# A change to a kernel

A Trainium2 kernel in raw Bass. Each change is traced through the code before it is run; then its result is given, and at the end why.

## The inputs

From the reference program:

~~~python
D_MODEL = 1024
BATCH = 1
SEQ = 1024
DEPTH = 1
PLE_DIM = 256
ATTN_HEADS = 8
ATTN_KV_HEADS = 2
ATTN_HEAD_DIM = 64
ATTN_GROUPS = ATTN_HEADS // ATTN_KV_HEADS
WINDOW = 128
ATTN_BLOCK = 128
ROPE_THETA = 10000.0
DN_HEADS = 4
DN_HEAD_DIM = 128
DN_CONV = 4
DN_CHUNK = 64
D_FF = 4 * D_MODEL
EPS = 1e-6
ATTN_Q = ATTN_HEADS * ATTN_HEAD_DIM
ATTN_KV = ATTN_KV_HEADS * ATTN_HEAD_DIM
DN_W = DN_HEADS * DN_HEAD_DIM
MIX_WIDTH = ATTN_Q + DN_W
SPLIT_SIZES = (ATTN_Q, ATTN_KV, ATTN_KV, DN_W, DN_W, DN_W, DN_W, DN_HEADS, DN_HEADS)
D_IN = sum(SPLIT_SIZES)
CONV_CH = 3 * DN_W
D_MIX = D_MODEL
POOL_WINDOWS = (2, 4, 8, 16)
POOL_GROUPS = len(POOL_WINDOWS)
POOL_CH = 64
POOL_WIDTH = POOL_GROUPS * POOL_CH
MAX_WIN = max(POOL_WINDOWS)
HGRN_WIDTH = D_MIX - POOL_WIDTH
HGRN_HEAD_DIM = 128
HGRN_HEADS = HGRN_WIDTH // HGRN_HEAD_DIM
CHUNK = 64
D_FF_2 = 4 * D_MODEL
RMS_EPS = 1e-5
IN_WIDTH = POOL_WIDTH + 4 * HGRN_WIDTH
_drawn_inputs = setup_inputs
def setup_inputs(seed=0):
    out = dict(first_inputs(seed))
    for name, value in second_inputs(seed + 1).items():
        if name != "x":
            out[name + "_2"] = value
    return out
def setup_inputs(seed=0):
    import zlib
    import numpy as np
    out = dict(_drawn_inputs(seed))
    spreads = {}
    factors = {'norm_mix': 3.431,
     'dn_norm': 5.731,
     'sinks': 64.0,
     'norm_mlp': 8.507,
     'norm_ple': 200.0,
     'p': 6.068,
     'w_ple_gate': 8.0,
     'w_ple_proj': 6.09}
    for name, (base, spread) in spreads.items():
        noise = np.random.default_rng([zlib.crc32(name.encode()), seed]).standard_normal(out[name].shape)
        drawn = base * np.exp(spread * noise) if base else spread * noise
        out[name] = __import__('jax').numpy.asarray(drawn.astype(out[name].dtype))
    for name, factor in factors.items():
        out[name] = (out[name] * factor).astype(out[name].dtype)
    return out
~~~

## The kernel

This version passes the check below. Parts that the changes do not touch are left out, as marked.

~~~python
from contextlib import ExitStack
import numpy as np
import concourse.bass as bass
from concourse import mybir
F32 = mybir.dt.float32
F32R = mybir.dt.float32r
I32 = mybir.dt.int32
ACT = mybir.ActivationFunctionType
ALU = mybir.AluOpType
AX_X = mybir.AxisListType.X
P = 128
SEQ = 1024
D = 1024
KT = D // P
HALF = 512
# ... lines 16 to 22 left out
LEVELS = 7
# ... lines 24 to 57 left out
C_IDENT, C_ONES, C_TRI, C_DECAY, C_LEVEL = 0, P, 2 * P, 3 * P, 4 * P
C_POOLT = C_LEVEL + LEVELS * P
# ... lines 60 to 73 left out
def constants():
# ... lines 75 to 81 left out
    for n in range(LEVELS):
# ... lines 83 to 104 left out
def build(nc, w_stream, w_up, w_down, x_t, p_t, params, pool_w, consts, att_masks, rope_cos, rope_sin, h_spill, h_ops,
          out_t):
    ctx = ExitStack()
    with ctx:
# ... lines 109 to 138 left out
        w_sum = place("w_sum", [P, HALF])
# ... lines 140 to 143 left out
        B = [work[:, KT + n, :] for n in range(KT)]
        pairs = ctx.enter_context(nc.psum_tensor("pairs", [P, 2, SEQ], F32))
        mid = ctx.enter_context(nc.psum_tensor("mid", [P, 4, HALF], F32))
        mid01 = mid[:, 0:2, :].rearrange("p a b -> p (a b)")
        mid23 = mid[:, 2:4, :].rearrange("p a b -> p (a b)")
# ... lines 149 to 155 left out
        LEFT, RIGHT = slice(0, HALF), slice(HALF, SEQ)
# ... lines 157 to 168 left out
        def half_tiles(t, first):
            return [t[:, first + k // 2, (k % 2) * HALF:(k % 2 + 1) * HALF] for k in range(8 if first else 4)]
# ... lines 171 to 174 left out
        def bank(g):
            return mid[:, g % 8, :] if g % 8 < 4 else pairs[:, g % 8 // 2 - 2, (g % 2) * HALF:(g % 2 + 1) * HALF]
# ... lines 177 to 179 left out
        def up_raw(u0, z):
            return w_raw[:, (u0 + z // 2) % 2, (z % 2) * HALF:(z % 2 + 1) * HALF]
        def half_slot(w, u0, g):
            n = ((1, 0, 2, 3)[g % 4] if g < U_STEPS else (g - U_STEPS) % 4) ^ (2 * (u0 % 2))
            return w[:, n // 2, (n % 2) * HALF:(n % 2 + 1) * HALF]
# ... lines 185 to 209 left out
        norm_sums, norm_log, norm_rows = mid[:, 1, 0:QUARTER], tmp[:, 1, 0:QUARTER], mid[:, :, 0:QUARTER]
# ... lines 211 to 221 left out
        ident = cst[:, C_IDENT:C_IDENT + P]
# ... lines 223 to 235 left out
        def halves(ap, n):
            v = ap.rearrange("p (m t) -> p m t", t=2 << n)
            return v[:, :, 0:1 << n], v[:, :, 1 << n:2 << n]
        def blocks(ap, n):
            return ap.rearrange("p (m t) -> p m t", t=1 << n)
        def sem(name):
            return ctx.enter_context(nc.semaphore(name))
# ... lines 243 to 266 left out
        for name in (
# ... lines 268 to 273 left out
            "bt", "y_psum", "y", "p1_psum", "p2_psum", "t_new", "tt_new",
# ... lines 275 to 290 left out
        def bump(h, per, k):
            return h * per + k
        block = ctx.enter_context(nc.Block())
        @block.sync
        def _(sp):
# ... lines 296 to 309 left out
            def mlp(b, u0, prefetch):
                def load_up(i, z):
                    unit = w_up[b, 2 * (i - 1) + z // 2]
                    sp.dma_start(up_raw(u0, z), unit[:, (z % 2) * HALF:(z % 2 + 1) * HALF]).then_inc(quad_in[z], 16)
# ... lines 314 to 422 left out
        def _(pool):
            def split(slot, loaded, started, n):
# ... lines 425 to 430 left out
                nc.gpsimd.tensor_tensor(w_lo[:, slot, :], w_raw[:, slot, :], w_hi[:, slot, :],
                                        ALU.subtract).then_inc(w_split, 1)
# ... lines 433 to 440 left out
            def mlp(b, u0):
                for g in range(STEPS):
                    pool.wait_ge(s["part_hi"], b * STEPS + g + 1)
                    nc.gpsimd.tensor_tensor(half_slot(w_lo, u0, g), weight_source(u0, g), half_slot(w_hi, u0, g),
                                            ALU.subtract).then_inc(s["part_lo"], 1)
            units(2, U_PROJ)
            mlp(0, U_MLP1)
            for n in range(2):
                pool.wait_ge(w_hi_done, U_PROJ + n + 1)
                nc.gpsimd.tensor_tensor(w_lo[:, n, :], w_raw[:, n, :], w_hi[:, n, :],
                                        ALU.subtract).then_inc(w_split, 1)
# ... lines 452 to 455 left out
        def _(pe):
# ... lines 457 to 460 left out
            def part_of_product(unit, use, slot, pair, some, kts, col, stride, hi, lo, first=True, x_count=None,
                                passes=(0, 1, 2), enter=0, full=pair_full):
                for kt in some:
# ... lines 464 to 471 left out
                    for n in passes:
                        w, x = ((whi, hi), (whi, lo), (wlo, hi))[n]
                        for b in range(2):
                            ins = mm(pairs[:, pair, b * HALF:(b + 1) * HALF], w, x[kt][:, b * HALF:(b + 1) * HALF],
# ... lines 476 to 505 left out
            def sum_rows(out2, src, sem_out):
                for b in range(2):
                    ins = mm(out2[:, b * HALF:(b + 1) * HALF], ones, src[:, b * HALF:(b + 1) * HALF], True, True)
# ... lines 509 to 520 left out
            def transposes(dst, src, sem_out):
                for c in range(CH):
                    ins = nc.tensor.transpose(dst[:, c * P:(c + 1) * P], src[:, c * P:(c + 1) * P], ident)
# ... lines 524 to 530 left out
            def mlp(b, u0, v0, norm, split):
                def step(g, x, ready):
# ... lines 533 to 536 left out
                    for j in range(4):
                        if ready is not None:
                            pe.wait_ge(*ready(j))
                        cols = slice(j * P, (j + 1) * P)
                        mm(out, whi[:, cols], hi[:, j, :], j == 0, False)
                        mm(out, whi[:, cols], lo[:, j, :], False, False)
                        ins = mm(out, wlo[:, cols], hi[:, j, :], False, j == 3)
# ... lines 544 to 546 left out
                def bank_read(g):
# ... lines 548 to 550 left out
                    elif g == 4:
                        pe.wait_ge(s["up_y"], b * NPAIR * 4 + 4)
                    elif 0 <= old < U_STEPS:
# ... lines 554 to 558 left out
                    elif old >= U_STEPS:
# ... lines 560 to 583 left out
            for c in range(CH):
                ins = nc.tensor.transpose(mid[:, 0, c * 8:(c + 1) * 8], tmp[0:8, 0, c * P:(c + 1) * P], ident[0:8, 0:8])
# ... lines 586 to 591 left out
            mm(mid[:, 0, 256:288], tri, small[:, 32:64], True, True).then_inc(s["gcum_psum"], 1)
            att_unit(5)
            att_unit(6)
            def scores(n):
# ... lines 596 to 598 left out
                for j in range(GRP):
                    for kv in range(KVH):
                        rows, bank = slice(kv * HD, kv * HD + HD), 2 * kv + j // 2
                        ins = mm(mid[:, bank, (j % 2) * 256:(j % 2) * 256 + 256], A[j][rows, n * P:(n + 1) * P],
                                 A[4][rows, k0:k0 + 2 * P], True, True)
                ins.then_inc(s["s_psum"], 1)
            def probs_transposed(i):
# ... lines 606 to 609 left out
                elif n >= 1:
                    pe.wait_ge(s["att_out"], n)
                for kb in range(2):
                    for j in range(GRP):
                        ins = nc.tensor.transpose(pairs[:, 1, kb * HALF + j * P:kb * HALF + (j + 1) * P],
                                                  att_probs(i)[:, j, kb * P:(kb + 1) * P], ident)
                ins.then_inc(s["pt_psum"], 1)
            def values(n):
                pe.wait_ge(s["pt_ready"], KVH * (n + 1))
                for kb in range(2):
                    for kv in range(KVH):
                        v0 = (max(n - 1, 0) + kb) * P + kv * HD
                        ins = mm(pairs[kv * HD:kv * HD + HD, 1, 0:HALF], B[7][:, v0:v0 + HD],
                                 B[kv][:, kb * HALF:(kb + 1) * HALF], kb == 0, kb == 1)
                ins.then_inc(s["o_psum"], 1)
            def head0(steps):
                for step in steps:
                    k, kt = divmod(step, KT)
                    if kt == 0:
                        pe.wait_ge(evacuated, V_DN + k)
                    part_of_product(U_DN + k, V_DN + k, (U_DN + k) % 2, 0, [kt], KT, 0, P, X_HI, X_LO)
            head0(range(KT - 2))
            pe.wait_ge(s["roped"], 5)
            pe.wait_ge(s["gate_step"], 6)
            pe.wait_ge(s["v_tok"], 1)
            pe.wait_ge(evacuated, U_DN)
            scores(0)
            head0(range(KT - 2, KT))
            for n in range(CH):
                if n + 1 < CH:
                    scores(n + 1)
                head0([att_fill(n, 0)])
                probs_transposed(KVH * n)
                head0([att_fill(n, 1)])
                probs_transposed(KVH * n + 1)
                head0([att_fill(n, 2)])
                values(n)
            pe.wait_ge(s["att_out"], CH)
            def dn_head(h, nxt):
                def fill_scan(place):
                    for n in range(30 * place // (3 * CH), 30 * (place + 1) // (3 * CH)):
                        fill(22 + n // 3, passes=(n % 3,))
                def fill(*steps, passes=(0, 1, 2), all_steps=nxt):
                    steps = [step for step in steps if all_steps or step < HELD]
                    if nxt:
                        next_head(U_DN, V_DN, h, steps, passes)
                    else:
                        output_part(U_WO, V_WO, KT + 1, steps, passes)
                fill(*range(0, 8))
                pe.wait_ge(s["dn_act"], bump(h, 6, 1))
                pe.wait_ge(s["o_step"], bump(h, 2, 1))
                sum_rows(mid01, tmp[:, 0, :], s["ssum_psum"])
                fill(8, 9)
                pe.wait_ge(s["dn_act"], bump(h, 6, 2))
                sum_rows(mid23, tmp[:, 1, :], s["ssum_psum"])
                fill(10, 11, 12)
                pe.wait_ge(s["g_set"], bump(h, 2, 1))
                pe.wait_ge(s["dn_act"], bump(h, 6, 4))
                for c in range(CH):
                    ins = mm(mid01[:, c * P:(c + 1) * P], B[7][:, c * P:(c + 1) * P], tri, True, True)
                ins.then_inc(s["g_psum"], 1)
                pe.wait_ge(s["l2"], bump(h, 2, 2))
                for c in range(CH):
                    kc = A[1][:, c * P:(c + 1) * P]
                    ins = mm(mid23[:, c * P:(c + 1) * P], kc, kc, True, True)
                ins.then_inc(s["kq_psum"], 1)
                pe.wait_ge(s["dn_exp"], bump(h, 3, 1))
                pe.wait_ge(s["dn_arg"], bump(h, 2, 2))
                transposes(mid01, A[1], s["kq_psum"])
                fill(13)
                pe.wait_ge(s["kd"], bump(h, 1, 1))
                for c in range(CH):
                    ins = mm(mid01[:, c * P:(c + 1) * P], A[1][:, c * P:(c + 1) * P], A[0][:, c * P:(c + 1) * P],
                             True, True)
                ins.then_inc(s["kq_psum"], 1)
                fill(14)
                t_, tt, y = chunks(B[4]), chunks(B[5]), chunks(B[6])
                for n in range(LEVELS):
                    bt = chunks(B[7] if n % 2 == 0 else B[1])
                    for g in range(2):
                        e = 2 * n + g
                        m0, m1 = mid[:, 2 * g, :], mid[:, 2 * g + 1, :]
                        pe.wait_ge(s["bt"], bump(h, 2 * LEVELS, e + 1))
                        if n == 0:
                            pe.wait_ge(s["att"], bump(h, 1, 1))
# ... lines 695 to 701 stand in the diff
                                ins = nc.tensor.transpose(y_c, bt_c, ident)
# ... lines 703 to 708 stand in the diff
                        for g in range(2):
                            for c in range(4):
                                ins = nc.tensor.transpose(mid[:, 2 * g + 1, c * P:(c + 1) * P],
                                                          A[2][:, (4 * g + c) * P:(4 * g + c + 1) * P], ident)
                            ins.then_inc(s["vt_psum"], 1)
                    if n:
                        for g in range(2):
# ... lines 716 to 726 stand in the diff
                            ins.then_inc(s["p2_psum"], 1)
                pe.wait_ge(s["tt_new"], bump(h, 14, 14))
                pe.wait_ge(s["scaled"], bump(h, 2, 2))
                for c in range(CH):
                    cs = slice(c * P, (c + 1) * P)
                    pe.wait_ge(s["state_new"], bump(h, CH + 1, c + 1))
                    mm(mid[:, 2, 0:P], A[6][:, cs], state[:, c % 2, :], True, True).then_inc(s["scan_psum"], 1)
                    mm(mid01[:, cs], state[:, c % 2, :], A[5][:, cs], True, False)
                    fill_scan(3 * c)
                    pe.wait_ge(s["scan_sb"], bump(h, 2 * CH, 2 * c + 1))
                    mm(mid[:, 3, 0:P], B[5][:, cs], state[:, 2, :], True, True).then_inc(s["scan_psum"], 1)
                    fill_scan(3 * c + 1)
                    pe.wait_ge(s["scan_sb"], bump(h, 2 * CH, 2 * c + 2))
                    mm(mid[:, 2, P:2 * P], B[0][:, cs], state[:, 3, :], True, True).then_inc(s["scan_psum"], 1)
                    fill_scan(3 * c + 2)
                    ins = mm(mid01[:, cs], state[:, 3, :], B[3][:, cs], False, True)
                ins.then_inc(s["dn_o_psum"], 1)
                pe.wait_ge(s["o_act"], bump(h, 3, 1))
                pe.wait_ge(s["state_new"], bump(h, CH + 1, CH + 1))
                sum_rows(mid23, tmp[:, 0, :], s["o_sum_psum"])
                if not nxt:
                    fill(*range(HELD, 4 * KT), all_steps=True)
            with pe.Fori(0, DN_H - 1) as h:
                dn_head(h, True)
            dn_head(DN_H - 1, False)
            output_rest(U_WO, V_WO, KT + 1)
            mlp(0, U_MLP1, V_MLP1, 1, 2)
            pe.wait_ge(s["ple_split"], 2)
            pe.wait_ge(s["down_add"], added(0, DCH - 1, 6, 2))
            for q in range(2):
                for k in range(4):
                    m = 4 * q + k
                    product(U_PROJ + q, V_PROJ + m, (U_PROJ + q) % 2, (V_PROJ + m) % 2, 2, k * P, HALF,
                            [P_HI[:, n, :] for n in range(2)], [P_LO[:, n, :] for n in range(2)], first=k == 0)
                    if m in (2, 3, 5, 6):
                        j = (0, 2, 4, 6)[(2, 3, 5, 6).index(m)]
                        square_sum(2, j, PLE_SQ[j])
                        square_sum(2, j + 1, PLE_SQ[j + 1])
            log_rows(2)
            for m in range(KT):
                unit, use, x_count = U_PLEG + m, V_PLEG + m, 3 * KT + 1 if m == 0 else None
                proj(unit, use, unit, use, x_count=x_count)
            proj(U_POOL, V_POOL, U_POOL, V_POOL, x_count=4 * KT + 1)
            pe.wait_ge(acc_done, 5 * KT)
            sum_rows(mid01, SUM_H, s["two_sums_psum"])
            sum_rows(mid23, SUM_HG, s["two_sums_psum"])
            proj(U_POOL + 1, V_POOL + 1, U_POOL + 1, V_POOL + 1)
            for k in range(4):
                proj(U_HG + k, V_HG + k, U_HG + k, V_HG + k)
            pe.wait_ge(s["pool_w_in"], 16)
            pe.wait_ge(s["two_step"], 1)
            for j in range(2):
                pe.wait_ge(s["pool_step"], POOL_STEPS[j])
                for b in range(2):
                    ins = mm(mid[:, 2 * j + b, :], pool_w_sb[:, j * P:(j + 1) * P], B[6 + j][:, b * HALF:(b + 1) * HALF],
                             True, True)
                ins.then_inc(s["pool_psum"], 1)
            pe.wait_ge(s["pool_out"], 2)
            def hg_head(h, nxt):
                def fill(*steps, all_steps=nxt):
                    steps = [step for step in steps if all_steps or step < HELD]
                    if nxt:
                        next_head(U_HG, V_HG, h, steps)
                    else:
                        output_part(U_WO2, V_WO2, 5 * KT + 1, steps)
                fill(*range(0, 6))
                pe.wait_ge(s["hg_o_step"], bump(h, 2, 1))
                pe.wait_ge(evacuated, V_HG + h * 4 + 3)
                transposes(mid01, A[2], s["vk_psum"])
                fill(*range(6, 16))
                pe.wait_ge(s["hkd"], bump(h, 1, 1))
                transposes(mid23, B[4], s["vk_psum"])
                pe.wait_ge(s["vk_t"], bump(h, 2, 1))
                for c in range(CH):
                    ins = mm(mid01[:, c * P:(c + 1) * P], A[5][:, c * P:(c + 1) * P], B[6][:, c * P:(c + 1) * P],
                             True, True)
                ins.then_inc(s["sc_psum"], 1)
                for n in range(LEVELS):
                    pe.wait_ge(s["hx"], bump(h, 2 * LEVELS, 2 * n + 2))
                    if n == 0:
                        pe.wait_ge(s["vk_t"], bump(h, 2, 2))
                    else:
                        pe.wait_ge(s["sc"], bump(h, LEVELS + 1, n))
                    x = B[7] if n % 2 == 0 else A[7]
                    dst = mid23 if n % 2 == 0 else mid01
                    for c in range(CH):
                        xc = x[:, c * P:(c + 1) * P]
                        ins = mm(blocks(dst[:, c * 64:(c + 1) * 64], n), xc, halves(xc, n)[1], True, True)
                    ins.then_inc(s["sc_psum"], 1)
                    fill(16 + 2 * n, *([17 + 2 * n] if n < LEVELS - 1 else []))
                pe.wait_ge(s["sc"], bump(h, LEVELS + 1, LEVELS))
# ... lines 818 to 821 left out
                pe.wait_ge(s["sc"], bump(h, LEVELS + 1, LEVELS + 1))
                pe.wait_ge(s["hqb"], bump(h, 1, 1))
                for c in range(CH):
                    cs = slice(c * P, (c + 1) * P)
# ... lines 826 to 843 left out
        def _(act):
# ... lines 845 to 869 left out
            act.dma_start(B[2][:, 0:HALF], att_masks).then_inc(s["masks_in"], 16)
# ... lines 871 to 907 left out
            def block_out(n):
                act.wait_ge(s["o_psum"], n + 1)
                a(mix[:, 0:GRP, n * P:(n + 1) * P], pairs[:, 1, 0:HALF].rearrange("p (j q) -> p j q", j=GRP),
# ... lines 911 to 927 left out
            def dn_head(h, z=A[3], last=False):
# ... lines 929 to 955 left out
                for n in range(1, LEVELS):
                    for g in range(2):
                        act.wait_ge(s["y_psum"], bump(h, 14, 2 * n + g + 1))
                        a(y[:, 4 * g:4 * g + 4, :], chunks(mid[:, 2 * g, :], 4), ACT.Copy, s["y"])
# ... lines 960 to 963 left out
                for g in range(2):
                    act.wait_ge(s["vt_psum"], bump(h, 2, g + 1))
                    a(A[7][:, g * HALF:(g + 1) * HALF], mid[:, 2 * g + 1, :], ACT.Copy, s["vt"])
# ... lines 967 to 991 left out
            def mlp(b, u0, v0, n, e, gain, before, halfway, next_weights, ending):
# ... lines 993 to 1001 left out
                def part_hi(g):
# ... lines 1003 to 1016 left out
                    elif g < 4:
                        act.wait_ge(s["up_full"], 2 * (b + 1))
                    elif U_STEPS <= g < U_STEPS + 4:
# ... lines 1020 to 1050 left out
                for g in range(STEPS):
# ... lines 1052 to 1074 left out
                    elif g in (step_index(2, 0, 0), step_index(2, 3, 0)):
                        halfway(int(g == step_index(2, 3, 0)))
                    elif g in (STEPS - 3, STEPS - 1):
# ... lines 1078 to 1149 left out
            def hg_head(h, last=False):
# ... lines 1151 to 1170 left out
                for n in range(LEVELS):
                    act.wait_ge(s["hd"], bump(h, 2 * LEVELS, 2 * n + 2))
# ... lines 1173 to 1195 left out
        def _(dve):
            def tt(out, a, b, op, sem_out):
                return nc.vector.tensor_tensor(out, a, b, op).then_inc(sem_out, 1)
            def gain_lo(gain, j, n):
                dve.wait_ge(hi_done, n + 1)
                nc.vector.scalar_tensor_tensor(x_lo[:, j, :], res[:, j, :], par[:, gain + j:gain + j + 1],
                                               x_hi[:, j, :], ALU.mult, ALU.subtract).then_inc(x_ready, 1)
# ... lines 1203 to 1211 left out
            tt(w_lo[:, 0, :], w_raw[:, 0, :], w_hi[:, 0, :], ALU.subtract, w_split)
            for j in range(KT):
                gain_lo(G_MIX, j, j)
            tok = mid[:, 0, 0:64].rearrange("p (c j) -> p j c", j=8)
# ... lines 1216 to 1249 left out
            nc.vector.tensor_copy(small[:, 160:192], mid[:, 0, 256:288]).then_inc(s["gate_step"], 1)
# ... lines 1251 to 1255 left out
            def masked_max(i):
# ... lines 1257 to 1265 left out
                nc.vector.scalar_tensor_tensor(
                    sc, mid[:, 2 * kv:2 * kv + 2, :].rearrange("p a (j k) -> p (a j) k", j=2), HD ** -0.5,
# ... lines 1268 to 1275 left out
                tt(stat[:, st + 8:st + 12], sink, mx, ALU.subtract, s["s_bias"])
# ... lines 1277 to 1291 left out
            for i in range(CH * KVH):
                normalize(i)
                for k in (1, 2):
                    if last_fill[KT * k + KT - 1] == i:
                        take(V_DN + k, 0, HEAD0[k])
                if i + 2 < CH * KVH:
                    masked_max(i + 2)
            take(V_DN + 3, 0, HEAD0[3])
            dve.wait_ge(s["pt_psum"], CH * KVH)
            def split_mix(n, tiles_):
                for j in tiles_:
                    dve.wait_ge(hi_done, n * KT + j + 1)
                    tt(x_lo[:, j, :], mix[:, j, :], x_hi[:, j, :], ALU.subtract, x_ready)
            def partial_out(v_out, m, reloads):
                dve.wait_ge(x_in[m], 16 * reloads)
                dve.wait_ge(pair_full, v_out + m + 1)
                tt(mix[:, m, :], mix[:, m, :], pairs[:, (v_out + m) % 2, :], ALU.add, evacuated)
            def conv(h, n, raw=A, ahead=0, taps=range(4)):
                src, dst = raw[n], A[(4, 5, 7)[n]]
                def tap(j):
                    return par[:, bass.ds(P_CONV + h * 12 + ahead * 12 + n * 4 + j, 1)]
                if 0 in taps:
                    dve.wait_ge(evacuated, V_DN + h * 4 + ahead * 4 + n + 1)
                    nc.vector.tensor_scalar(dst, src, tap(3), None, ALU.mult).then_inc(s["conv"], 1)
                for j in taps:
                    if j == 0:
                        continue
                    dve.wait_ge(s["conv"], bump(h, 12, 12 * ahead + 4 * n + j))
                    nc.vector.scalar_tensor_tensor(dst[:, j:], src[:, :SEQ - j], tap(3 - j), dst[:, j:],
                                                   ALU.mult, ALU.add).then_inc(s["conv"], 1)
            conv(0, 0, HEAD0)
            def dn_head(h, nxt, raw=A):
                def partial(m):
                    if not nxt:
                        partial_out(V_WO, m, 2)
                if not nxt:
                    split_mix(1, range(KT - 1))
                def take_next(k):
                    if nxt:
                        take(V_DN + h * 4 + 4 + k, V_DN + k, A[k])
                conv(h, 1, raw)
                partial(0)
                if raw is HEAD0:
                    dve.wait_ge(s["o_psum"], CH)
                g_col = small[:, bass.ds(160 + h * CH, CH)]
                nc.vector.tensor_copy(chunks(B[7]), along(small[:, bass.ds(32 + h * CH, CH)], P)).then_inc(s["g_set"], 1)
                partial(1)
                tt(chunks(B[6]), along(g_col, P), over(decay_bias, CH), ALU.add, s["g_set"])
                for n in range(2):
                    dve.wait_ge(s["dn_act"], bump(h, 6, 4 + 2 * n))
                    tt(A[n], A[n], tmp[:, n, :], ALU.mult, s["l2"])
                dve.wait_ge(s["dn_exp"], bump(h, 3, 1))
                tt(stat[:, 8:16], chunks(mid01)[:, :, P - 1], g_col, ALU.subtract, s["dn_arg"])
                dve.wait_ge(s["g_set"], bump(h, 2, 2))
                tt(B[1], mid01, B[6], ALU.subtract, s["dn_arg"])
                partial(2)
                dve.wait_ge(s["kq_psum"], bump(h, 3, 2))
                dve.wait_ge(s["dn_exp"], bump(h, 3, 2))
                tt(chunks(B[0]), chunks(mid01), along(stat[:, 8:16], P), ALU.mult, s["kd"])
                dve.wait_ge(s["kq_psum"], bump(h, 3, 1))
                dve.wait_ge(s["dn_exp"], bump(h, 3, 3))
                lt, dec = chunks(B[2]), chunks(B[1])
                for c in range(CH):
                    nc.vector.scalar_tensor_tensor(lt[:, c, :], chunks(mid23)[:, c, :], small[:, bass.ds(h * CH + c, 1)],
                                                   dec[:, c, :], ALU.mult, ALU.mult).then_inc(s["lt"], 1)
                dve.wait_ge(s["kq_psum"], bump(h, 3, 3))
                tt(B[3], mid01, B[1], ALU.mult, s["att"])
                def part(n, g):
                    bt = chunks(B[7] if n % 2 == 0 else B[1])
                    if n >= 2:
                        dve.wait_ge(s["y_psum"], bump(h, 14, 2 * (n - 2) + g + 1))
                    if n == 2:
                        dve.wait_ge(s["tt_new"], bump(h, 14, g + 1))
                    tt(bt[:, 4 * g:4 * g + 4, :], lt[:, 4 * g:4 * g + 4, :], over(level(n), 4), ALU.mult, s["bt"])
                t_, tt_ = chunks(B[4]), chunks(B[5])
                dve.wait_ge(s["lt"], bump(h, CH, CH))
                dve.wait_ge(s["att"], bump(h, 1, 1))
                part(0, 0)
                part(0, 1)
                for n in range(LEVELS):
                    if n + 1 < LEVELS:
                        part(n + 1, 0)
                        part(n + 1, 1)
                    for g in range(2):
                        e = 2 * n + g
                        gs = slice(4 * g, 4 * g + 4)
                        m0, cols = chunks(mid[:, 2 * g, :], 4), slice(HALF * g, HALF * (g + 1))
                        if n == 0:
                            dve.wait_ge(s["bt"], bump(h, 14, g + 1))
# ... lines 1381 to 1394 stand in the diff
                        dve.wait_ge(s["scaled"], bump(h, 2, n + 1))
                        take_next(n)
                    if n in (2, 3):
                        conv(h, 2, raw, taps=((0, 1), (2, 3))[n - 2])
                    if n == 3:
                        partial(3)
                    if n == 4:
                        partial(4)
                nc.vector.memset(state[:, 0, :], 0.0).then_inc(s["state_new"], 1)
                for c in range(CH):
                    cs = slice(c * P, (c + 1) * P)
                    if c == 0:
                        dve.wait_ge(s["vt"], bump(h, 2, 2))
                    dve.wait_ge(s["scan_psum"], bump(h, 3 * CH, 3 * c + 1))
                    tt(state[:, 2, :], A[7][:, cs], mid[:, 2, 0:P], ALU.subtract, s["scan_sb"])
                    dve.wait_ge(s["scan_psum"], bump(h, 3 * CH, 3 * c + 2))
                    nc.vector.tensor_scalar(state[:, 3, :], mid[:, 3, 0:P], small[:, bass.ds(h * CH + c, 1)], None,
                                            ALU.mult).then_inc(s["scan_sb"], 1)
                    dve.wait_ge(s["scan_psum"], bump(h, 3 * CH, 3 * c + 3))
                    dve.wait_ge(s["state_new"], bump(h, CH + 1, c + 1))
                    nc.vector.scalar_tensor_tensor(state[:, (c + 1) % 2, :], state[:, c % 2, :],
                                                   A[4][:, c * P + P - 1:c * P + P], mid[:, 2, P:2 * P],
                                                   ALU.mult, ALU.add).then_inc(s["state_new"], 1)
                    if c == 2:
                        take_next(2)
                        partial(5)
                    if c == 5:
                        partial(6)
                if nxt:
                    dve.wait_ge(s["state_new"], bump(h, CH + 1, CH + 1))
                    conv(h, 0, ahead=1)
                dve.wait_ge(s["o_act"], bump(h, 3, 3))
                nc.vector.scalar_tensor_tensor(tmp[:, 1, :], mid01, par[:, P_DNN:P_DNN + 1], tmp[:, 0, :],
                                               ALU.mult, ALU.mult).then_inc(s["o_step"], 1)
                dve.wait_ge(s["o_step"], bump(h, 2, 2))
                dve.wait_ge(s["silu"], bump(h, 4, 4))
                tt(work[:, bass.ds(h + 4, 1), :].rearrange("p a n -> p (a n)"), tmp[:, 1, :], A[3], ALU.mult, s["o_step"])
                if nxt:
                    dve.wait_ge(s["o_step"], bump(h, 2, 3))
                take_next(3)
            dn_head(0, True, HEAD0)
            with dve.Fori(1, DN_H - 1) as h:
                dn_head(h, True)
            dn_head(DN_H - 1, False)
            def residual_out(v_out, n, gain, split, res7, reloads):
                split_mix(n, [KT - 1])
                dve.wait_ge(x_in[KT - 1], 16 * reloads)
                for pos, m in enumerate(OUT_ORDER):
                    dve.wait_ge(pair_full, v_out + KT + pos)
                    tt(res[:, m, :], res7 if m == KT - 1 else mix[:, m, :], pairs[:, (v_out + KT - 1 + pos) % 2, :],
                       ALU.add, evacuated)
                    if pos == KT - 2:
                        gain_lo(gain, 0, split * KT)
                for j in range(1, KT):
                    gain_lo(gain, j, split * KT + j)
            def mlp(b, u0, v0, norm, gain, next_lo, p_lo):
                g0, quads = b * STEPS, b * (NPAIR - 1)
                def t_sums(p):
                    n = b * 16 + 4 * T_ORDER.index(p)
                    for j in range(4):
                        g1, g2 = par[:, gain + j:gain + j + 1], par[:, gain + 4 + j:gain + 5 + j]
                        if p in (7, 5):
                            dve.wait_ge(s["t_base"], b * 8 + 4 * T_ORDER.index(p) + j + 1)
                        elif p == 6:
                            dve.wait_ge(s["t_sum"], b * 16 + 4 + j + 1)
                            dve.wait_ge(s["t_ready"], b * 16 + j + 1)
                        else:
                            dve.wait_ge(s["t_ready"], n - 4 + j + 1)
                        out, src, g, less = {7: (h_out[4 + j], res[:, 4 + j, RIGHT], g2, h_out[4 + j]),
                                             5: (h_out[j], res[:, j, RIGHT], g1, h_out[j]),
                                             6: (h_out[4 + j], res[:, 4 + j, RIGHT], g2, h_out[j]),
                                             4: (h_out[4 + j], res[:, 4 + j, LEFT], g2, h_out[4 + j])}[p]
                        nc.vector.scalar_tensor_tensor(out, src, g, less, ALU.mult, ALU.subtract).then_inc(s["t_sum"], 1)
                def t_lo(p):
                    n = b * 16 + 4 * T_ORDER.index(p)
                    for j in range(4):
                        dve.wait_ge(s["t_hi"], n + j + 1)
                        tt(UP_X[p][1][:, j, :], h_out[j] if p == 5 else h_out[4 + j], UP_X[p][0][:, j, :], ALU.subtract,
                           s["t_ready"])
                def up_sum(i, k):
                    n = quads + i - 1
                    if k == 0:
# ... lines 1477 to 1480 left out
                        tt(w_sum[:, :], up_raw(u0, A11), up_raw(u0, A21), ALU.subtract, s["up_sum"])
                    elif k == 1:
                        dve.wait_ge(quad_in[A22], up_loaded(b, i))
                        tt(up_raw(u0, A21), up_raw(u0, A21), up_raw(u0, A22), ALU.add, s["up_sum"])
                    elif k == 2:
                        dve.wait_ge(s["part_lo"], g0 + 7 * (i - 1) + 1)
                        dve.wait_ge(s["up_sum"], 4 * n + 2)
                        tt(up_raw(u0, A11), up_raw(u0, A21), up_raw(u0, A11), ALU.subtract, s["up_sum"])
                    else:
# ... lines 1490 to 1492 left out
                        tt(w_sum[:, :], up_raw(u0, A12), up_raw(u0, A11), ALU.subtract, s["up_sum"])
# ... lines 1494 to 1496 left out
                def h_sums(i):
                    n = (b * NPAIR + i) * 4
                    for k, (p, x, y) in enumerate(((7, H22, H12), (5, H12, H11), (6, H22, OP_OUT[5]))):
# ... lines 1500 to 1504 left out
                        tt(OP_OUT[p], x, y, ALU.subtract, s["up_t"])
                def h_last_sum(i):
# ... lines 1507 to 1510 left out
                    tt(OP_OUT[4], H21, OP_OUT[6], ALU.subtract, s["up_t"])
                def up_step(i, k):
# ... lines 1513 to 1519 left out
                    elif k == 1 and i > 1:
                        h_last_sum(i - 1)
                    elif k == 2 and i < NPAIR - 1:
                        up_sum(i + 1, 0)
                    elif k == 3:
# ... lines 1525 to 1534 left out
                    elif k == 4:
# ... lines 1536 to 1542 left out
                    elif k == 5:
# ... lines 1544 to 1550 left out
                    elif k == 6:
# ... lines 1552 to 1554 left out
                def h_lo(o, j):
                    q = o % 7
                    dve.wait_ge(s["h_hi"], (b * 7 * DCH + o) * 4 + j + 1)
                    tt(DOWN_X[q][1][:, j, :], H_RAW[o % 2][:, j, :], DOWN_X[q][0][:, j, :], ALU.subtract, s["h_lo"])
                def down_sums(c, m):
# ... lines 1560 to 1568 left out
                    tt(w21, w11, w21, ALU.subtract, s["down_sum"])
                    dve.wait_ge(s["part_lo"], g0 + step_index(c, 0, m) + 1)
                    dve.wait_ge(s["down_sum"], n + 1)
                    tt(w11, s1, w11, ALU.subtract, s["down_sum"])
                def down_sum4(c, m):
# ... lines 1574 to 1576 left out
                    tt(W_RAW[A12][:, m, :], W_RAW[A12][:, m, :], W_RAW[A11][:, m, :], ALU.subtract, s["down_sum"])
                def add_u2(m, tile_, half):
                    tt(res[:, tile_, half], res[:, tile_, half], quad[m], ALU.add, s["u2_added"])
                def down_step(c, q, m):
# ... lines 1581 to 1592 left out
                    elif q in (0, 2):
# ... lines 1594 to 1596 left out
                    elif q in (3, 4):
                        add(c12, s["down_add"])
                    elif q in (5, 6):
# ... lines 1600 to 1606 left out
                    elif last and q == 4:
# ... lines 1608 to 1637 left out
                for d in range(D_STEPS):
# ... lines 1639 to 1642 left out
                    elif d == 1:
# ... lines 1644 to 1649 left out
                    elif 8 <= d % 28 <= 11:
# ... lines 1651 to 1661 left out
            def p_lo(n):
                dve.wait_ge(s["ple_hi"], n + 1)
                tt(P_LO[:, n, :], p_raw[:, n, :], P_HI[:, n, :], ALU.subtract, s["ple_split"])
# ... lines 1665 to 1682 left out
            def gain12_lo(tiles_):
                for j in tiles_:
                    dve.wait_ge(hi_done, 4 * KT + j + 1)
                    nc.vector.scalar_tensor_tensor(x_lo[:, j, :], res[:, j, :], gain12[:, j:j + 1], x_hi[:, j, :],
                                                   ALU.mult, ALU.subtract).then_inc(x_ready, 1)
# ... lines 1688 to 1724 left out
            lo_, hi_ = slice(0, 64), slice(64, P)
            for j in range(2):
                dve.wait_ge(evacuated, V_POOL + j + 1)
                src = B[j]
                for n in range(2 + 2 * j):
                    w = 1 << n
                    last = n == 1 + 2 * j
                    rows = hi_ if last else slice(0, P)
# ... lines 1733 to 1737 left out
                for rows, wsum in ((lo_, prev), (hi_, src)):
                    steps[0] += 1
                    nc.vector.scalar_tensor_tensor(B[6 + j][rows, 16:], wsum[rows, 16:],
                                                   cst[rows, C_POOLW + j:C_POOLW + j + 1], B[j][rows, 16:],
                                                   ALU.mult, ALU.subtract).then_inc(s["pool_step"], 1)
                    step(wsum[rows, 0:16], wsum[rows, 0:16], cst[rows, C_POOLT + 16 * j:C_POOLT + 16 * (j + 1)], ALU.mult)
                    step(B[6 + j][rows, 0:16], wsum[rows, 0:16], B[j][rows, 0:16], ALU.subtract)
# ... lines 1745 to 1751 left out
            def hg_head(h, nxt):
# ... lines 1753 to 1760 left out
                def level_arg(n):
                    w = 1 << n
                    e = A[6] if n % 2 == 0 else A[2]
                    b_k, b_q = halves(A[4], n)
                    e_k, e_q = halves(e, n)
                    ref = along(b_k[:, :, w - 1], w)
                    if n >= 2:
                        dve.wait_ge(s["hx"], bump(h, 2 * LEVELS, 2 * n - 2))
                    if n == 1:
                        dve.wait_ge(s["vk_psum"], bump(h, 2, 1))
                    tt(e_k, ref, b_k, ALU.subtract, s["hd"])
                    tt(e_q, b_q, ref, ALU.subtract, s["hd"])
                def level_operand(n):
                    e = A[6] if n % 2 == 0 else A[2]
                    x = B[7] if n % 2 == 0 else A[7]
                    e_k, e_q = halves(e, n)
                    x_k, x_q = halves(x, n)
                    dve.wait_ge(s["he"], bump(h, LEVELS, n + 1))
                    if n >= 2:
                        dve.wait_ge(s["sc_psum"], bump(h, LEVELS + 1, n))
                    tt(x_k, halves(A[5], n)[0], e_k, ALU.mult, s["hx"])
                    tt(x_q, halves(B[6], n)[1], e_q, ALU.mult, s["hx"])
                dve.wait_ge(s["hz"], bump(h, 3, 3))
                nc.vector.scalar_tensor_tensor(A[6], A[1], 0.0, A[5], ALU.min, ALU.subtract).then_inc(s["hlf"], 1)
                dve.wait_ge(s["hlf"], bump(h, 1, 1))
                tt(A[5], A[6], A[1], ALU.subtract, s["hk_arg"])
                for c in range(CH):
                    cs = slice(c * P, (c + 1) * P)
# ... lines 1789 to 1792 left out
                tt(chunks(B[4]), along(b[:, :, P - 1], P), b, ALU.subtract, s["hkd_arg"])
# ... lines 1794 to 1806 left out
                dve.wait_ge(s["sc_psum"], bump(h, LEVELS + 1, 1))
                tt(chunks(B[2]), chunks(mid01), over(ident, CH), ALU.mult, s["sc"])
                partial(2)
                for n in range(LEVELS):
                    if n + 2 < LEVELS:
                        level_arg(n + 2)
                    if n + 1 < LEVELS:
                        level_operand(n + 1)
                    dve.wait_ge(s["sc_psum"], bump(h, LEVELS + 1, n + 2))
                    dve.wait_ge(s["sc"], bump(h, LEVELS + 1, n + 1))
# ... lines 1817 to 1819 left out
                    new = (mid23 if n % 2 == 0 else mid01)[:, 0:HALF].rearrange("p (c m t) -> p c m t", **per_chunk)
                    mask = halves(level(n), n)[1].bitcast(I32)
# ... lines 1822 to 1828 left out
                for c in range(CH - 1):
                    cs, ns = slice(c * P, (c + 1) * P), slice((c + 1) * P, (c + 2) * P)
# ... lines 1831 to 1852 left out
def program(inputs, bacc):
# ... lines 1854 to 1856 left out
    def unit(w, cols):
        return tiles(w[:, cols]).reshape(P, 1024)
# ... lines 1859 to 1882 left out
    units += [tiles(x["w_ple_proj"][0][:, HALF * q:HALF * (q + 1)]).reshape(P, 1024) for q in range(2)]
# ... lines 1884 to 1927 left out
    aps["h_ops"] = nc.dram_tensor("h_ops", (7, P, NPAIR, HALF), F32, kind="Internal").ap()
# ... lines 1929 to 1938 left out
~~~

## The check

Each version is built for the chip and then run in the instruction-level simulator with its race detector on. The run must end, and the outputs must be finite and agree with the reference within bounds. A version can fail by a data race, a semaphore race, a deadlock, NaN or inf, wrong values, a read of memory that it has not written, or a refusal by the build. The simulator fills memory that was never written with NaN and refuses most reads of bytes that still belong to an earlier tile.

## Change 1, to the kernel above

~~~diff
--- before.py
+++ after.py
@@ -695,7 +695,6 @@
                             pe.wait_ge(s["lt"], bump(h, CH, CH))
                         else:
                             pe.wait_ge(s["t_new"], bump(h, 12, e - 1))
-                            pe.wait_ge(s["tt_new"], bump(h, 14, e - 1))
                         for c in range(4):
                             y_c, bt_c = m0[:, c * P:(c + 1) * P], bt[:, 4 * g + c, :]
                             if n == 0:
@@ -703,6 +702,12 @@
                             else:
                                 ins = mm(y_c, bt_c, t_[:, 4 * g + c, :], True, True)
                         ins.then_inc(s["y_psum"], 1)
+                    if n >= 2:
+                        for g in range(2):
+                            pe.wait_ge(s["t_new"], bump(h, 12, 2 * n + g - 1))
+                            for c in range(4):
+                                ins = nc.tensor.transpose(mid[:, 2 * g + 1, c * P:(c + 1) * P], t_[:, 4 * g + c, :], ident)
+                            ins.then_inc(s["p2_psum"], 1)
                     fill(15 + n)
                     if n == LEVELS - 1:
                         pe.wait_ge(s["silu"], bump(h, 4, 4))
@@ -716,11 +721,13 @@
                             e = 2 * n + g
                             m0, m1 = mid[:, 2 * g, :], mid[:, 2 * g + 1, :]
                             pe.wait_ge(s["y"], bump(h, 12, e - 1))
+                            pe.wait_ge(s["tt_new"], bump(h, 14, e - 1))
                             if n < LEVELS - 1:
                                 for c in range(4):
                                     ins = mm(blocks(m1[:, c * 64:(c + 1) * 64], n), tt[:, 4 * g + c, :],
                                              halves(y[:, 4 * g + c, :], n)[0], True, True)
                                 ins.then_inc(s["p1_psum"], 1)
+                                continue
                             for c in range(4):
                                 ins = mm(blocks(m0[:, c * 64:(c + 1) * 64], n), y[:, 4 * g + c, :],
                                          halves(tt[:, 4 * g + c, :], n)[1], True, True)
@@ -1381,14 +1388,20 @@
                             tt(tt_[:, gs, :], over(ident, 4), chunks(B[7])[:, gs, :], ALU.subtract, s["tt_new"])
                             dve.wait_ge(s["y_psum"], bump(h, 14, g + 1))
                             tt(t_[:, gs, :], over(ident, 4), m0, ALU.subtract, s["t_new"])
+                        elif n < LEVELS - 1:
+                            dve.wait_ge(s["p1_psum"], bump(h, 10, e - 1))
+                            t_k = halves(B[4][:, cols], n)[0]
+                            tt(t_k, t_k, blocks(mid[:, 2 * g + 1, 0:4 * 64], n), ALU.subtract, s["t_new"])
                         else:
-                            if n < LEVELS - 1:
-                                dve.wait_ge(s["p1_psum"], bump(h, 10, e - 1))
-                                t_k = halves(B[4][:, cols], n)[0]
-                                tt(t_k, t_k, blocks(mid[:, 2 * g + 1, 0:4 * 64], n), ALU.subtract, s["t_new"])
                             dve.wait_ge(s["p2_psum"], bump(h, 12, e - 1))
                             t_q = halves(B[5][:, cols], n)[1]
                             tt(t_q, t_q, blocks(mid[:, 2 * g, 0:4 * 64], n), ALU.subtract, s["tt_new"])
+                    if 1 <= n < LEVELS - 1:
+                        for g in range(2):
+                            cols = slice(HALF * g, HALF * (g + 1))
+                            dve.wait_ge(s["p2_psum"], bump(h, 12, 2 * n + g - 1))
+                            nc.vector.tensor_copy(halves(B[5][:, cols], n)[1], halves(mid[:, 2 * g + 1, :], n)[1])\
+                                .then_inc(s["tt_new"], 1)
                     if n < 2:
                         dve.wait_ge(s["l2"], bump(h, 2, 2))
                         tt(A[5 + n], A[n], A[4], ALU.mult, s["scaled"])
~~~

### Trace

1. The diff, hunk by hunk.
- Hunk 1 (PE, before the y matmuls into `m0 = mid[:, 2*g, :]`): drops the wait `tt_new >= e - 1`.
- Hunk 2 (PE, n >= 2): adds transposes of `t_` (B[4]) into bank `mid[:, 2*g+1]`, after `t_new >= 2n+g-1`, incrementing `p2_psum`.
- Hunk 3 (PE, second stage): adds the wait `tt_new >= e - 1`. A `continue` skips the p2 matmul into m0 for n < 6.
- Hunk 4 (DVE): for n = 1..5 the subtract into `t_q` (B[5]) becomes a `tensor_copy` from `mid[:, 2g+1]`, incrementing `tt_new`. Level 6 keeps the subtract from m0.

2. Counts per head, LEVELS = 7.
- `p2_psum`: transposes at n = 2..6 give 10, and the matmul at n = 6 gives 2. The total is 12, matching `bump(h, 12, ...)`.
- `tt_new`: 2 at n = 0, 10 copies, 2 subtracts at n = 6. The total is 14.
- `t_new`: 2 at n = 0 and 10 at n = 1..5. The total is 12.
- `p1_psum`: 10, unchanged.
All four match the constants.

3. Pairing of the `p2_psum` values. The transposes of PE level n, group g, are increment 2(n-2)+g+1. The copy of DVE level m waits for 2m+g-1, so m = n-1 waits for 2n+g-3, the same number. For m = 1: values 1, 2, from PE n = 2. For m = 5: values 9, 10, from PE n = 6. DVE n = 6 waits for e-1 = 11, 12, the two matmuls. One engine increments it, and the Trainium skill, "TensorE: Matmul & The Clock Gate", states that matmuls, transposes being matmuls, complete in program order. The pairing holds.

4. Meaning of `t_new` and `tt_new` values. DVE level n, group g, produces value 2n+g+1 on both: `tt_new` 1, 2 at n = 0, copies 3, 4 at n = 1, up to 11, 12 at n = 5. A PE wait for e-1 = 2n+g-1 therefore means level n-1 of the same group is done. At n = 2, g = 0 the transposes wait for `t_new >= 3`, the level-1 update of t, group 0. This is the right data.

5. Deadlock? PE n = 2: y(g) needs `bt` 5, 6 and `t_new` 3, 4. DVE issues `part(2, g)` at the top of level 1, then the t subtracts, all before its first copy. The copies wait for `p2_psum` 1, 2, which PE issues with only `t_new` waits in front. The second stage of n = 2 waits for `y` (ACT, needing only `y_psum`) and `tt_new` 3, 4. DVE level 2 starts with `part(3, g)`, which waits for `y_psum` 3, 4, long given. At n = 6: `part(6)` is issued at the top of level 5, then `t_new` 11, 12, transposes, copies `tt_new` 11, 12, and the matmuls give 11, 12. The `silu` wait on PE comes after the transposes, so the level-5 copies do not depend on it. It needs the conv taps of DVE levels 2 and 3, issued earlier. No cycle appears.

6. Bank m1 = `mid[:, 2g+1]` for n = 2..5, access by access.
- p1 matmul of level n-1 writes it. The DVE subtract reads it after `p1_psum`.
- The transposes overwrite it after `t_new >= 2n+g-1`, which that subtract increments.
- The copy reads it after `p2_psum`.
- The p1 matmul of level n writes it after the moved wait `tt_new >= e-1`, which that copy increments.
Each handover has a semaphore.

7. Bank m1 at n = 6. After `fill(21)` the block `if n == LEVELS - 1` runs `pe.wait_ge(s["silu"], ...)` and then transposes `A[2]` into `mid[:, 2 * g + 1, c * P:(c + 1) * P]`, incrementing `vt_psum`. Before the change, the last DVE read of that bank was the level-5 subtract, covered by `t_new` 11, 12 ahead of the y matmuls. Now the level-5 copies read `mid[:, 1]` and `mid[:, 3]` after the new transposes of n = 6. Does PE wait for those copies (`tt_new` 11, 12) before the v transposes?

8. The lines between them. Lines 703 to 708 appear in full in hunk 2: 703 `else:`, 704 `mm`, 705 `y_psum`, 706 `fill(15 + n)`, 707 `if n == LEVELS - 1:`, 708 the `silu` wait. Then `for g in range(2):` follows directly. No `tt_new` wait stands there. The old wait for 11, 12 stood before the y matmuls and was removed. The new one stands in the `if n:` stage, after the v transposes. The last `tt_new` waits PE passed are 9, 10 at n = 5.

9. Indirect order through another wait?
- `t_new` 11, 12 and `bt` 13, 14 are incremented by DVE instructions issued before the level-5 copies.
- `silu` 4 is incremented on ACT, in omitted lines. DVE has no conv work after level 3 within the levels. An ACT wait for `tt_new` 11, 12 had no purpose in the old code's silu.
- `fill(21)` calls `next_head` or `output_part`, whose bodies are left out. It is step 21, in `next_head` kt = 5 of the third unit. The DVE increments of `evacuated` near it are `take_next(0)`, `take_next(1)` at levels 0 and 1, `partial(3)`, `partial(4)` at levels 3 and 4, all before the level-5 copies. The next ones, `take_next(2)` and `partial(5)`, sit in the scan, behind PE's second stage, so a wait on them would hang.
No increment issued after the copies can gate the v transposes. The DVE read and the PE write of banks 1 and 3 of `mid` are unordered. The Trainium skill, "PSUM — Partial Sum Buffer", states that two engines on one bank and quadrant collide, and here the bytes also overlap.

10. A second pair on the same banks. ACT reads `mid[:, 2 * g + 1, :]` after `vt_psum` only, so its read is unordered against the copy too. If the v transposes land first, B[5] receives v data.

11. Bank m0 after the removed wait. DVE read m0 at n = 0 (covered by `t_new` 1, 2) and now only at n = 6 afterwards. The y matmul of level n overwrites m0 after ACT's copy of level n-1, by `y >= e-1` waited in the earlier second stage. At n = 6 the p2 matmul waits for `y` 11, 12. The scan starts after `tt_new >= 14`. Closed by these waits.

12. B[5] and B[4]. The level-n copy writes B[5] after `p2_psum`, which follows the p1 matmuls of level n that read it, in PE order. The subtract of level n writes B[4] after `p1_psum`, which follows that level's transposes. The level-6 subtract follows the level-5 copy through `tt_new`, PE and `p2_psum`. At n = 1 the p1 matmul waits for `tt_new` 1, 2.

13. Operands and values. The copy is fp32 PSUM to fp32 SBUF, both sides `halves(..., n)[1]` of 512 columns, shape [128, 256 >> n, 1 << n]. The transposes are 128×128 fp32 within one bank. The old code updated the k columns of t and the q columns of tt at level n as mirror images. Copying the q columns of the transposed t gives the new upper-right blocks plus unchanged ones, so values agree when ordered.

14. Weighing. Counts, deadlock and legality close. The missing order of steps 7 to 9 exists on every schedule, at head 0, level 6, and is met at or before the moment any wrong value arises. The remaining doubt is an omitted wait inside `fill` or ACT. The forecast is a data race on `mid[:, 1]` and `mid[:, 3]`.

Verdict before the run: it fails with a data race (chance of passing: 6 in 100).

### Result

The version failed with a data race.

~~~text
PsumBankConflict: PSUM bank conflict (core 0): DVE READ(mid) and the earlier PE WRITE(mid) both use PSUM bank 5, partitions 0-31, and nothing orders them: the earlier instruction is PE instruction #1113 and engine DVE is only synchronized with PE instructions through #1099.
Prior Instruction I-3406 :  PE Matmult out=[dt.float32@mid_set+896:[[2048, 128], [1, 128]]] in=[dt.float32@cst_61_set:[[1448, 128], [1, 128]], dt.float32@res_49_set+2432:[[8192, 128], [1, 128]]] start_tensor_calc=True stop_tensor_calc=True is_transpose=True tile_size=(128, 128) tile_position=(0, 0)  update:S[vt_psum]++1
Current Instruction I-16885 : DVE TensorCopy wait:S[p2_psum]>=9 out=[dt.float32@work_54_set+13344:[[16384, 128], [64, 8], [1, 32]]] in=[dt.float32@mid_set+544:[[2048, 128], [64, 8], [1, 32]]]  update:S[tt_new]++1
~~~

## Trying a fix

Steps 7 to 9 found this. PE I-3406, marked `vt_psum`, is the group 0 v transpose at `mid_set+896`; DVE I-16885, waiting for `p2_psum` 9, is the level-5 copy. PE needs `tt_new` 12 before either v transpose, which also closes step 10.

~~~diff
--- before.py
+++ after.py
@@ -712,4 +712,5 @@
                     if n == LEVELS - 1:
                         pe.wait_ge(s["silu"], bump(h, 4, 4))
+                        pe.wait_ge(s["tt_new"], bump(h, 14, 2 * LEVELS - 2))
                         for g in range(2):
                             for c in range(4):
~~~

With LEVELS = 7 the wait is for 12, the second level-5 copy, so both reads precede the v transposes and the ACT reads behind them. The copies need `p2_psum` 9 and 10, issued by PE before this wait, and nothing printed makes them need `vt_psum`, so no cycle should arise. No count changes. The remaining risk is a second ordering fault hidden in left-out lines. Chance of passing: 90 in 100.

The patched version passed the check.

The run confirms the added wait. The patched version was not run on a chip. The patch cures the fault and keeps the change. "PE needs `tt_new` 12 before either v transpose" is too strong: group 0 needs only 11 and group 1 needs 12. Group 0 therefore also waits for the group 1 copy, an overlap given up. The forecast's risk rested on left-out lines, and none showed.

## Why change 1 failed

The rule, from the message: accesses of two engines to one PSUM bank and quadrant must be ordered, here by a semaphore wait, direct or through a chain of waits. The Trainium skill, "PSUM — Partial Sum Buffer", agrees and states that such a collision raises an error and corrupts reads. The two accesses could collide in this way on the chip, and B[5] could also receive `A[2]` data.

In the original kernel the last DVE read of the bank before these transposes was the level-5 subtract, covered by `pe.wait_ge(s["t_new"], bump(h, 12, e - 1))`.

The trace in hindsight. Steps 7 and 8 decided it, and both hold.

Step 9 rested on left-out lines: the ACT source of `silu` and the bodies of `next_head` and `output_part`. Step 5's claim that `silu` needs the conv taps was a guess. The message settles step 14's doubt for head 0, g = 0: no omitted wait orders the pair. The copy's pattern `[64, 8], [1, 32]` confirms step 13's shape at level 5.

The second pair of step 10, ACT's read against the copy, is ordered in the patched version. There the increments of `vt_psum` follow the new `tt_new` wait.

To carry over. When a change adds a later reader of a PSUM bank inside a loop, list every next access to that bank by another engine, including one that runs only on the last trip. Check that something that orders it behind the new reader, such as a wait on the new reader's increment or a chain of waits that leads back to it, stands before that access, not after it.
